# Transformer block with chunked attention, spatial gating and product-key expert layer

A Trainium2 kernel in raw Bass, and a series of changes to it. Each change is traced through the code, then its result is given.

The kernel gives each engine one hand-written instruction stream and orders the streams only by counting semaphores. After modulation, attention and the gated position mix, eight heads of product-key search run as a loop: the scalar engine splits the query weights and empties PSUM banks, the tensor engine forms queries and scores, the vector engine finds the top sixteen in `top16`, and gpsimd computes the low weight parts and weighs the hits. The search results become gate tiles in DRAM, and a second loop then streams the expert tiles, with `down`, `up`, `gate`, `gel` and `acts` in two slots and `uhi`, `ulo`, `ahi` and `alo` in two groups of two. A buffer is reused only after a wait that covers its last reader, directly or through another engine's count. The vector engine orders many of its dependent steps through `Chain`, which counts marked instructions on the semaphore `dve`.

## The inputs

The reference program's inputs, by name, type and shape:

~~~text
x: float32 [1, 512, 1024]
c: float32 [1, 1024]
w_ada: float32 [1, 1024, 6144]
b_ada: float32 [1, 6144]
g_pre_mix: float32 [1, 1024]
g_post_mix: float32 [1, 1024]
g_pre_ffn: float32 [1, 1024]
g_post_ffn: float32 [1, 1024]
w_in: float32 [1, 1024, 1792]
attn_sinks: float32 [1, 8]
sgu_norm: float32 [1, 512]
sgu_w: float32 [1, 4, 128, 128]
sgu_b: float32 [1, 4, 128]
w_out: float32 [1, 1024, 1024]
peer_query: float32 [1, 1024, 2048]
peer_keys: float32 [1, 8, 2, 128, 128]
peer_down: float32 [1, 16384, 1024]
peer_up: float32 [1, 16384, 1024]
~~~

## The kernel

This version passes the check below. Parts that the changes do not touch are left out, as marked.

~~~python
from contextlib import ExitStack
import concourse.bass as bass
from concourse import mybir
F32 = mybir.dt.float32
F32R = mybir.dt.float32r
U32 = mybir.dt.uint32
ALU = mybir.AluOpType
ACT = mybir.ActivationFunctionType
AXX = mybir.AxisListType.X
P = 128
D = 1024
T = 512
KT = D // P
NB = T // P
HEADS, KV_HEADS, HD = 8, 2, 64
CHUNK = 64
ATT = HEADS * HD
KVW = KV_HEADS * HD
SGU = D - ATT
GROUPS = SGU // P
IN_W = ATT + 2 * KVW + 2 * SGU
K_AT, V_AT = ATT, ATT + KVW
U_AT, SV_AT = ATT + 2 * KVW, ATT + 2 * KVW + SGU
PH = 8
TOPK = 16
KEYS = 128
TILES = KEYS
EPS = 1e-6
LOWEST = -3.0e38
ADA_COLUMN_A = [2, 3, 0, 1]
ADA_ROW_1 = [4, 5]
ADA_COLUMN_B = [8, 9, 6, 7]
ADA_ROW_2 = [10, 11]
ADA_ORDER = ADA_COLUMN_A + ADA_ROW_1 + ADA_COLUMN_B + ADA_ROW_2
ADA_SLOTS = 3
SH1, SC1, SH2, SC2 = 0, 8, 24, 32
ROW_C, ROW_B, ROW_G1, ROW_G2, ROWS = 0, 8, 56, 64, 72
Z_SV, Z_U, Z_K, Z_Q, Z_V, Z_VS, Z_JOBS = 0, 4, 8, 9, 13, 14, 15
Z_BANKS = [5, 6, 7, 1, 2, 3, 4]
HEAD_STEPS = 3 * 20 + 5
TB = 8
GROUP = 2
class Chain:
    def __init__(self, eng, sem):
        self.eng, self.sem, self.base, self.n = eng, sem, 0, 0
    def mark(self, ins):
        ins.then_inc(self.sem, 1)
        self.n += 1
    def wait(self):
        self.eng.wait_ge(self.sem, self.base + self.n)
    def link(self, ins):
        self.mark(ins)
        self.wait()
    def enter(self, turn, per_turn):
        self.before, self.per_turn = self.base + self.n, per_turn
        self.base, self.n = turn * per_turn + self.before, 0
    def leave(self, turns):
        assert self.n == self.per_turn, self.n
        self.base, self.n = self.before + turns * self.per_turn, 0
class Region:
    def __init__(self, nc, start, limit):
        self.nc, self.at, self.limit = nc, start, limit
    def __call__(self, name, shape, dt=F32):
        size = 4
        for n in shape:
            size *= n
        t = self.nc.alloc_sbuf_tensor_at(name, [P] + list(shape), dt, offset=self.at)
        self.at += -(-size // 32) * 32
        assert self.at <= self.limit, (name, self.at - self.limit)
        return t
def build_block(nc, x, c, w_ada, b_ada, g_pre_mix, g_post_mix, g_pre_ffn, g_post_ffn, w_in, attn_sinks,
                sgu_norm, sgu_w, sgu_b, w_out, peer_query, peer_keys, peer_down, peer_up, out):
    ctx = ExitStack()
    with ctx:
        def sem(name):
            return ctx.enter_context(nc.semaphore(name))
# ... lines 77 to 102 left out
        HTW = CHUNK + T
# ... lines 104 to 132 left out
        r = Region(nc, ada_at, limit)
        keys = r("keys", [2 * PH, P])
        wq = [r(f"wq{i}", [KT, P]) for i in range(2)]
        keysT = r("keysT", [2 * PH, P])
        wqhi = [r(f"wqhi{i}", [KT, P], F32R) for i in range(2)]
        wqlo = [r(f"wqlo{i}", [KT, P], F32R) for i in range(2)]
# ... lines 139 to 151 left out
        pairf = r("pairf", [2, NB, TOPK])
        best = r("best", [NB, PH, TOPK])
        bsum = r("bsum", [NB, PH])
        pick = r("pick", [3, NB, PH, TOPK])
        r = Region(nc, rest_at, w_in_at)
        pickT = r("pickT", [3, T])
# ... lines 158 to 175 left out
        bank = [ctx.enter_context(nc.psum_tensor(f"bank{i}", [P, 512], F32)) for i in range(8)]
        gates_dram = nc.dram_tensor("gates_dram", [TILES, KEYS, T], F32).ap()
# ... lines 178 to 186 left out
        def row(ap):
            return ap.broadcast_to([P] + list(ap.shape[1:]))
        def one(view, n):
            return view[bass.ds(n, 1)].rearrange("o p m -> (o p) m")
# ... lines 191 to 199 left out
        out_done = sem("out_done")
        ident_ok, zeros_ok = sem("ident_ok"), sem("zeros_ok")
        pe_rows, pe_wT, ada_used, pe_h1, pe_z = (sem(n) for n in ("pe_rows", "pe_wT", "ada_used", "pe_h1", "pe_z"))
        pe_s, pe_pt, pe_o, pe_sgu, pe_mix = (sem(n) for n in ("pe_s", "pe_pt", "pe_o", "pe_sgu", "pe_mix"))
        pe_keys, pe_h2, pe_q, pe_sc, pe_pick = (sem(n) for n in ("pe_keys", "pe_h2", "pe_q", "pe_sc", "pe_pick"))
        pe_g, pe_t, pe_d, pe_u = (sem(n) for n in ("pe_g", "pe_t", "pe_d", "pe_u"))
        act_silu, act_ss, act_root, act_h1, act_z, act_sv = (
            sem(n) for n in ("act_silu", "act_ss", "act_root", "act_h1", "act_z", "act_sv"))
        act_s, act_exp, act_pt, act_o = (sem(n) for n in ("act_s", "act_exp", "act_pt", "act_o"))
        act_keys, act_h2, act_wq, act_q, act_sc, act_gexp, act_pick, act_g = (
            sem(n) for n in ("act_keys", "act_h2", "act_wq", "act_q", "act_sc", "act_gexp", "act_pick", "act_g"))
        act_dhi, act_uhi, act_gelu, act_ahi = (sem(n) for n in ("act_dhi", "act_uhi", "act_gelu", "act_ahi"))
        dve = sem("dve")
        dve_c, dve_ms, dve_xn1, dve_mod, dve_h1, dve_wT = (
            sem(n) for n in ("dve_c", "dve_ms", "dve_xn1", "dve_mod", "dve_h1", "dve_wT"))
        dve_center, dve_vn, dve_sgu, dve_sub, dve_p, dve_gg = (
            sem(n) for n in ("dve_center", "dve_vn", "dve_sgu", "dve_sub", "dve_p", "dve_gg"))
        dve_mix, dve_x1, dve_xn2, dve_htmp, dve_h2 = (
            sem(n) for n in ("dve_mix", "dve_x1", "dve_xn2", "dve_htmp", "dve_h2"))
        dve_top, dve_pair, dve_sel, dve_bsub, dve_pick, dve_hot = (
            sem(n) for n in ("dve_top", "dve_pair", "dve_sel", "dve_bsub", "dve_pick", "dve_hot"))
        dve_dlo, dve_act, dve_alo, dve_y = (sem(n) for n in ("dve_dlo", "dve_act", "dve_alo", "dve_y"))
        pool_wq, pool_hit, pool_ulo, pool = (sem(n) for n in ("pool_wq", "pool_hit", "pool_ulo", "pool"))
        block = ctx.enter_context(nc.Block())
        @block.sync
        def _(sp):
# ... lines 226 to 229 left out
            def load_ada(n):
                q = ADA_ORDER[n]
                if n >= ADA_SLOTS:
                    sp.wait_ge(ada_used, n - ADA_SLOTS + 1)
                sp.dma_start(ada[n % ADA_SLOTS][:], ada_v[:, :, q * 512:q * 512 + 512]).then_inc(ada_in[n % ADA_SLOTS], 16)
# ... lines 235 to 257 left out
            def load_wq(h, s):
                sp.dma_start(wq[s][:], wq_v[:, :, bass.ds(h * 256 + s * P, P)]).then_inc(wq_in[s], 16)
            for s in range(2):
                load_wq(0, s)
            with sp.Fori(1, PH) as h:
                for s in range(2):
                    sp.wait_ge(act_wq, 2 * h - 1 + s)
# ... lines 265 to 272 left out
            def load_tile(n, s):
                sp.dma_start(down[s][:], one(down_v, n)).then_inc(down_in[s], 16)
                sp.dma_start(up[s][:], one(up_v, n)).then_inc(up_in[s], 16)
                sp.dma_start(gate[s][:], one(gates_dram, n)).then_inc(gate_in[s], 16)
            for s in range(2):
                load_tile(s, s)
            with sp.Fori(0, TILES // 2 - 1) as i:
                for s in range(2):
                    n = 2 * i + s
                    sp.wait_ge(pe_t, 2 * n + 2)
                    sp.dma_start(down[s][:], one(down_v, n + 2)).then_inc(down_in[s], 16)
                    sp.wait_ge(pool_ulo, n + 1)
                    sp.dma_start(up[s][:], one(up_v, n + 2)).then_inc(up_in[s], 16)
                    sp.wait_ge(dve_act, n + 1)
                    sp.dma_start(gate[s][:], one(gates_dram, n + 2)).then_inc(gate_in[s], 16)
            for b in range(NB):
                sp.wait_ge(dve_x1, NB + b + 1)
                sp.dma_start(out_v[b], x1[:, b, :]).then_inc(out_done, 16)
            sp.wait_ge(out_done, 16 * NB)
        @block.gpsimd
        def _(gp):
            gp.memset(ident[:], 0.0).then_inc(pool, 1)
            gp.iota(iota[:], pattern=[[1, P]], base=0, channel_multiplier=0,
                    allow_small_or_imprecise_dtypes=True).then_inc(ident_ok, 1)
            gp.wait_ge(pool, 1)
            gp.affine_select(out=ident[:], in_=ident[:], compare_op=ALU.not_equal, fill=1.0, base=0,
                             pattern=[[-1, P]], channel_multiplier=1).then_inc(ident_ok, 1)
            gp.wait_ge(ident_ok, 2)
            gp.memset(hT[:, :, 0:CHUNK], 0.0).then_inc(zeros_ok, 1)
            gp.wait_ge(zeros_ok, 1)
            gp.memset(kT[:, 0:CHUNK], 0.0).then_inc(zeros_ok, 1)
            gp.wait_ge(zeros_ok, 2)
            gp.memset(wT[CHUNK:P, :, 0:CHUNK], 0.0).then_inc(zeros_ok, 1)
            def split_wq(h):
                for s in range(2):
                    gp.wait_ge(act_wq, 2 * h + s + 1)
                    gp.tensor_tensor(wqlo[s][:], wq[s][:], wqhi[s][:].bitcast(F32), ALU.subtract).then_inc(pool_wq, 1)
            def weigh_hits(h):
                gp.wait_ge(dve_pair, 2 * h + 2)
                for s in range(2):
                    gp.tensor_tensor(hit[s][:], hit[s][:],
                                     topf[:, s].unsqueeze(2).broadcast_to([P, NB, TOPK, TOPK]),
                                     ALU.mult).then_inc(pool_hit, 1)
            split_wq(0)
            with gp.Fori(1, PH) as h:
                split_wq(h)
                weigh_hits(h - 1)
            weigh_hits(PH - 1)
            gp.wait_ge(stored[0], 16 * NB // 2)
            gp.wait_ge(stored[1], 16 * NB // 2)
            def split_up(i, g):
                for s in range(2):
                    n = 2 * i + s
                    gp.wait_ge(act_uhi, n + 1)
                    gp.tensor_tensor(ulo[g][s][:], up[s][:], uhi[g][s][:].bitcast(F32), ALU.subtract).then_inc(pool_ulo, 1)
            with gp.Fori(0, TILES // (2 * GROUP)) as i:
                for g in range(2):
                    split_up(2 * i + g, g)
        @block.scalar
        def _(act):
# ... lines 333 to 345 left out
            act.wait_ge(dve_mod, 1)
            act.wait_ge(zeros_ok, 3)
            for j in range(1, KT, 2):
                act.wait_ge(pe_h1, j + 1)
# ... lines 350 to 374 left out
            def scores_out(b):
                if b >= 2:
                    act.wait_ge(pe_pt, 2 * b - 2)
                for s in range(2):
                    act.wait_ge(pe_s, 2 * b + s + 1)
                    act.activation(s_sb[b % 2][:, 4 * s:4 * s + 4, :].rearrange("p h k -> p (h k)"),
                                   bank[1 + s][:], ACT.Copy).then_inc(act_s, 1)
            def exps(b):
                act.wait_ge(dve_sub, 2 * b + 2)
                flat = s_sb[b % 2][:].rearrange("p h k -> p (h k)")
                act.activation(flat, flat, ACT.Exp).then_inc(act_exp, 1)
                act.activation(asink[:], asink[:], ACT.Exp).then_inc(act_exp, 1)
            def transposed_out(b):
                if b >= 2:
                    act.wait_ge(pe_o, b - 1)
                for s in range(2):
                    act.wait_ge(pe_pt, 2 * b + s + 1)
                    act.activation(pT[b % 2][:, 4 * s:4 * s + 4, :].rearrange("p h k -> p (h k)"),
                                   bank[3 + s][:], ACT.Copy).then_inc(act_pt, 1)
# ... lines 394 to 402 left out
                act.activation(catT[:, 0:4, b * P:(b + 1) * P],
                               bank[5][:].rearrange("p (h q) -> p h q", h=4), ACT.Copy).then_inc(act_o, 1)
            for b in range(NB):
                for s in range(2):
                    act.wait_ge(pe_mix, 2 * b + s + 1)
                    act.activation(xn2[:, b, s * 512:s * 512 + 512], bank[1 + 2 * (b % 2) + s][:], ACT.Square,
                                   accum_out=ssq[:, 8 + 2 * b + s:9 + 2 * b + s]).then_inc(act_ss, 1)
                act.wait_ge(dve_ms, 3 + 2 * b)
                act.activation(root[:, 8 + b:9 + b], ssq[:, 16 + b:17 + b], ACT.Sqrt).then_inc(act_root, 1)
                act.wait_ge(dve_x1, b + 1)
                act.activation(xn2[:, b, :], x1[:, b, :], ACT.Square, accum_out=ssq[:, 20 + b:21 + b]).then_inc(act_ss, 1)
                act.wait_ge(dve_ms, 4 + 2 * b)
                act.activation(root[:, 12 + b:13 + b], ssq[:, 20 + b:21 + b], ACT.Sqrt).then_inc(act_root, 1)
            for m in range(4):
                act.wait_ge(pe_keys, m + 1)
                act.activation(keysT[:, 4 * m:4 * m + 4, :].rearrange("p n k -> p (n k)"), bank[5 + m % 2][:],
                               ACT.Copy).then_inc(act_keys, 1)
            for j in range(KT):
                act.wait_ge(dve_htmp, j + 1)
                act.activation(h2hi[:, j, :], htmp[j % 2][:], ACT.Copy).then_inc(act_h2, 1)
            def head(h, first=False):
                for s in range(2):
                    act.wait_ge(wq_in[s], 16 * h + 16)
                    if not first:
                        act.wait_ge(pe_q, 2 * h)
                    act.activation(wqhi[s][:], wq[s][:], ACT.Copy).then_inc(act_wq, 1)
                for s in range(2):
                    act.wait_ge(pe_q, 2 * h + s + 1)
                    if not first:
                        act.wait_ge(pe_sc, 2 * h)
                    act.activation(pqT[s][:], bank[1 + s][:], ACT.Copy).then_inc(act_q, 1)
                for s in range(2):
                    act.wait_ge(pe_sc, 2 * h + s + 1)
                    if not first:
                        act.wait_ge(dve_top, h)
                    act.activation(score[s][:].rearrange("p b k -> p (b k)"), bank[3 + s][:],
                                   ACT.Copy).then_inc(act_sc, 1)
            head(0, first=True)
            with act.Fori(1, PH) as h:
                head(h)
            act.wait_ge(dve_bsub, 1)
            act.activation(best[:].rearrange("p b h k -> p (b h k)"),
                           pick[:, 2].rearrange("p b h k -> p (b h k)"), ACT.Exp).then_inc(act_gexp, 1)
            for k in range(3):
                act.wait_ge(pe_pick, k + 1)
                act.activation(pickT[:, k, :], bank[5 + k][:], ACT.Copy).then_inc(act_pick, 1)
            for b in range(NB):
                if b >= 2:
                    act.wait_ge(stored[b % 2], 16)
                with act.Fori(0, P // (2 * TB)) as i:
                    for u in range(2):
                        for s in range(2):
                            act.wait_ge(pe_g, b * 32 + 4 * i + 2 * u + s + 1)
                            act.activation(
                                stage[b % 2][:, :, bass.ds(i * (2 * TB) + u * TB + 4 * s, 4)].rearrange("p i t -> p t i"),
                                bank[1 + 2 * u + s][:].rearrange("p (t i) -> p t i", t=4),
                                ACT.Copy).then_inc(act_g, 1)
            for s in range(2):
                act.wait_ge(stored[s], 16 * NB // 2)
            def down_hi(n, s):
                for k in range(2):
                    act.wait_ge(pe_t, 2 * n + k + 1)
                    act.activation(dhi[s][:, 4 * k:4 * k + 4, :].rearrange("p k e -> p (k e)"), bank[k][:],
                                   ACT.Copy).then_inc(act_dhi, 1)
            def tile(i, g, s, first=False, second=False, last=False):
                n = 2 * i + s
                if not last:
                    down_hi(n + 1, 1 - s)
                if not first and not second:
                    act.wait_ge(pe_u, 8 * (i - 1))
                act.wait_ge(up_in[s], 16 * i + 16)
                act.activation(uhi[g][s][:], up[s][:], ACT.Copy).then_inc(act_uhi, 1)
                act.wait_ge(pe_d, n + 1)
                if not first:
                    act.wait_ge(dve_act, n - 1)
                act.activation(gel[s][:], bank[2 + s][:], ACT.Gelu).then_inc(act_gelu, 1)
                act.wait_ge(dve_act, n + 1)
                act.activation(ahi[g][s][:], acts[s][:], ACT.Copy).then_inc(act_ahi, 1)
            down_hi(0, 0)
            for g in range(2):
                for s in range(2):
                    tile(g, g, s, first=g == 0, second=g == 1)
            with act.Fori(1, TILES // 4 - 1) as i:
                for g in range(2):
                    for s in range(2):
                        tile(2 * i + g, g, s)
            for g in range(2):
                for s in range(2):
                    tile(TILES // 2 - 2 + g, g, s, last=g == 1 and s == 1)
            for b in range(NB):
                act.wait_ge(dve_y, 8 * (TILES // 2))
                act.activation(junk[:], y[:, b, :], ACT.Square, accum_out=ssq[:, 24 + b:25 + b]).then_inc(act_ss, 1)
                act.wait_ge(act_ss, NB + 3 * NB + b + 1)
            act.wait_ge(dve_ms, 3 + 2 * NB)
            act.activation(root[:, 16:20], ssq[:, 24:28], ACT.Sqrt).then_inc(act_root, 1)
        @block.vector
        def _(ve):
            ch = Chain(ve, dve)
            def mean_square(dst, src, width):
                return ve.tensor_scalar(dst, src, 1.0 / width, EPS, ALU.mult, ALU.add)
            ve.wait_ge(pe_rows, 1)
            ch.link(ve.tensor_copy(columns[:], bank[7][:, 0:ROWS]))
            ch.link(ve.tensor_copy(c_col[:], columns[:, 0:KT]))
            ve.tensor_copy(c_bc[:], c_col[:].unsqueeze(2).broadcast_to([P, KT, P])).then_inc(dve_c, 1)
            ve.wait_ge(zeros_ok, 3)
            ve.wait_ge(pe_wT, 1)
            got = bank[6][:].rearrange("p (g i) -> p g i", g=GROUPS)
# ... lines 510 to 517 left out
            def add_bias(first):
                ch.mark(ve.tensor_tensor(modc[:, first:first + KT], bank[0][:, first:first + KT],
                                         columns[:, ROW_B + first:ROW_B + first + KT], ALU.add))
            def make_scale(dst, first, row_g):
                return ve.scalar_tensor_tensor(out=dst[:], in0=modc[:, first:first + KT], scalar=1.0,
                                               in1=columns[:, row_g:row_g + KT], op0=ALU.add, op1=ALU.mult)
# ... lines 524 to 545 left out
            def softmax_front(b):
                s = s_sb[b % 2]
                ve.wait_ge(act_s, 2 * b + 2)
                if b == 0:
                    ch.link(ve.memset(s[0:CHUNK, :, 0:CHUNK], LOWEST))
                ch.link(ve.tensor_reduce(out=amax[:], in_=s[:], axis=AXX, op=ALU.max))
                ch.link(ve.tensor_tensor(amax[:], amax[:], sinks[:], ALU.max))
                ve.tensor_tensor(asink[:], sinks[:], amax[:], ALU.subtract).then_inc(dve_sub, 1)
                ve.tensor_tensor(s[:], s[:], amax[:].unsqueeze(2).broadcast_to([P, HEADS, P]),
                                 ALU.subtract).then_inc(dve_sub, 1)
            def softmax_back(b):
                s = s_sb[b % 2]
                ve.wait_ge(act_exp, 2 * b + 2)
                ch.link(ve.tensor_reduce(out=asum[:], in_=s[:], axis=AXX, op=ALU.add))
                ch.link(ve.tensor_tensor(asum[:], asum[:], asink[:], ALU.add))
                ch.link(ve.reciprocal(asum[:], asum[:]))
                ve.tensor_tensor(s[:], s[:], asum[:].unsqueeze(2).broadcast_to([P, HEADS, P]), ALU.mult).then_inc(dve_p, 1)
            def spatial(g):
                ve.wait_ge(pe_sgu, g + 1)
                dst = catT[:, 4 + g, :]
                ch.link(ve.tensor_tensor(dst.rearrange("p (b i) -> p b i", b=NB),
                                         bank[6][:].rearrange("p (b i) -> p b i", b=NB),
                                         sgub[:, g].unsqueeze(1).broadcast_to([P, NB, P]), ALU.add))
                ve.tensor_tensor(dst, dst, uT[:, g, :], ALU.mult).then_inc(dve_sgu, 1)
            def gate_half(n, gg, gp, s):
                ve.wait_ge(ada_used, n + 1)
                part = gg[:, s * 512:s * 512 + 512]
                ch.link(ve.tensor_tensor(part, bank[7][:], part, ALU.add))
                ve.wait_ge(gp_in, 32)
                ve.tensor_tensor(part, part, gp[:, s * 512:s * 512 + 512], ALU.mult).then_inc(dve_gg, 1)
            softmax_front(0)
            spatial(0)
# ... lines 578 to 598 left out
                    half = slice(s * 512, s * 512 + 512)
                    ve.scalar_tensor_tensor(out=xn2[:, b, half], in0=bank[1 + 2 * (b % 2) + s][:],
                                            scalar=root[:, 8 + b:9 + b], in1=gg1[:, half],
                                            op0=ALU.mult, op1=ALU.mult).then_inc(dve_mix, 1)
                ve.wait_ge(dve_mix, 2 * b + 2)
                ve.tensor_tensor(x1[:, b, :], x1[:, b, :], xn2[:, b, :], ALU.add).then_inc(dve_x1, 1)
                ve.wait_ge(act_ss, NB + 3 * b + 3)
                mean_square(ssq[:, 20 + b:21 + b], ssq[:, 20 + b:21 + b], D).then_inc(dve_ms, 1)
                ve.wait_ge(act_root, 4 + 2 * b)
                ch.link(ve.reciprocal(root[:, 12 + b:13 + b], root[:, 12 + b:13 + b]))
                ve.tensor_scalar(xn2[:, b, :], x1[:, b, :], root[:, 12 + b:13 + b], None, ALU.mult).then_inc(dve_xn2, 1)
            gate_half(10, gg2, gp2, 0)
            gate_half(11, gg2, gp2, 1)
            add_bias(SC2)
            add_bias(SH2)
            ch.wait()
            ch.link(make_scale(scale2, SC2, ROW_G2))
            for j in range(KT + 1):
                if j < KT:
                    ve.wait_ge(pe_h2, j + 1)
                    if j >= 2:
                        ve.wait_ge(dve_h2, j - 1)
                    ve.tensor_scalar(htmp[j % 2][:], bank[1 + j % 4][:], scale2[:, j:j + 1],
                                     modc[:, SH2 + j:SH2 + j + 1], ALU.mult, ALU.add).then_inc(dve_htmp, 1)
                if j >= 1:
                    ve.wait_ge(act_h2, j)
                    ve.tensor_tensor(h2lo[:, j - 1, :], htmp[(j - 1) % 2][:], h2hi[:, j - 1, :].bitcast(F32),
                                     ALU.subtract).then_inc(dve_h2, 1)
            def stand_alone():
                ve.nop(nofuse=True)
            def top16(values, found, places):
                for half in range(2):
                    k = slice(8 * half, 8 * half + 8)
                    stand_alone()
                    for b in range(NB):
                        ch.mark(ve.max(found(b)[:, k], values(b)))
                    ch.wait()
                    stand_alone()
                    for b in range(NB):
                        ch.mark(ve.max_index(places(b)[:, k], found(b)[:, k], values(b)))
                    if half == 0:
                        ch.wait()
                        stand_alone()
                        for b in range(NB):
                            ch.mark(ve.match_replace(out=values(b), in_to_replace=found(b)[:, k], in_values=values(b),
                                                     imm_value=LOWEST))
                        ch.wait()
            def halves(h, first=False):
                for s in range(2):
                    ve.wait_ge(act_sc, 2 * h + s + 1)
                    top16(lambda b: score[s][:, b, :], lambda b: top[:, s, b, :], lambda b: topi[:, s, b, :])
                ch.wait()
                if not first:
                    ve.wait_ge(pool_hit, 2 * h)
                ve.tensor_copy(topf[:], topi[:]).then_inc(dve_top, 1)
            def sums(h):
                ve.wait_ge(dve_top, h + 1)
                ch.link(ve.tensor_tensor(cand[:], top[:, 0].unsqueeze(3).broadcast_to([P, NB, TOPK, TOPK]),
                                         top[:, 1].unsqueeze(2).broadcast_to([P, NB, TOPK, TOPK]), ALU.add))
                top16(lambda b: cand[:, b].rearrange("p i j -> p (i j)"), lambda b: bests[:, b, :],
                      lambda b: besti[:, b, :])
                ch.wait()
                ch.mark(ve.tensor_copy(best[:, :, bass.ds(h, 1), :].rearrange("p b o k -> p b (o k)"), bests[:]))
# ... lines 662 to 669 left out
            def select(h):
                ve.wait_ge(pool_hit, 2 * h + 2)
                for s in range(2):
                    ve.tensor_reduce(out=pick[:, s, :, bass.ds(h, 1), :].rearrange("p b o k -> p b (o k)"),
                                     in_=hit[s][:], axis=AXX, op=ALU.add).then_inc(dve_sel, 1)
            halves(0, first=True)
            sums(0)
            with ve.Fori(1, PH) as h:
                ch.enter(h - 1, HEAD_STEPS)
                halves(h)
                select(h - 1)
                sums(h)
                ch.leave(PH - 1)
            select(PH - 1)
            first = best[:, :, :, 0:1].broadcast_to([P, NB, PH, TOPK])
            ve.tensor_tensor(pick[:, 2], best[:], first, ALU.subtract).then_inc(dve_bsub, 1)
            ve.wait_ge(act_gexp, 1)
            ch.link(ve.tensor_reduce(out=bsum[:], in_=best[:], axis=AXX, op=ALU.add))
            ch.link(ve.reciprocal(bsum[:], bsum[:]))
            ve.tensor_tensor(pick[:, 2], best[:], bsum[:].unsqueeze(3).broadcast_to([P, NB, PH, TOPK]),
                             ALU.mult).then_inc(dve_pick, 1)
            ve.wait_ge(act_pick, 3)
            def hot_rows(m, u):
                tokens = bass.ds(m * TB, TB)
                ve.tensor_tensor(onehot2[u][:], iota[:].unsqueeze(1).broadcast_to([P, TB, KEYS]),
                                 pickT[:, 1, tokens].unsqueeze(2).broadcast_to([P, TB, KEYS]), ALU.is_equal).then_inc(dve_hot, 1)
                for k in range(TB):
                    ve.tensor_scalar(gated1[u][:, k, :], iota[:], pickT[:, 0, bass.ds(m * TB + k, 1)],
                                     pickT[:, 2, bass.ds(m * TB + k, 1)], ALU.is_equal, ALU.mult).then_inc(dve_hot, 1)
            for u in range(2):
                hot_rows(u, u)
            with ve.Fori(1, T // (2 * TB)) as i:
                for u in range(2):
                    ve.wait_ge(pe_g, 4 * i + 2 * u - 2)
# ... lines 704 to 707 left out
            def down_lo(n, s):
                if n is not None:
                    ve.wait_ge(pe_d, n - 1)
                for k in range(2):
                    ve.wait_ge(act_dhi, 2 * (0 if n is None else n) + k + 1)
                    part = slice(4 * k, 4 * k + 4)
                    ve.tensor_tensor(dlo[s][:, part, :].rearrange("p k e -> p (k e)"), bank[k][:],
                                     dhi[s][:, part, :].rearrange("p k e -> p (k e)").bitcast(F32),
                                     ALU.subtract).then_inc(dve_dlo, 1)
            def add_y(i, q):
                ve.wait_ge(pe_u, 8 * i + q + 1)
                part = y[:, q // 2, (q % 2) * 512:(q % 2) * 512 + 512]
                ve.tensor_tensor(part, part, bank[4 + q % 4][:], ALU.add).then_inc(dve_y, 1)
            def tile(i, g, s, first=False, last=False):
                n = 2 * i + s
                if not last:
                    down_lo(n + 1, 1 - s)
                if not first:
                    for q in range(4 * s, 4 * s + 4):
                        add_y(i - 1, q)
                ve.wait_ge(act_gelu, n + 1)
                ve.wait_ge(gate_in[s], 16 * i + 16)
                if not first:
                    ve.wait_ge(dve_alo, n - 1)
                ve.tensor_tensor(acts[s][:], gel[s][:], gate[s][:], ALU.mult).then_inc(dve_act, 1)
                ve.wait_ge(act_ahi, n + 1)
                ve.tensor_tensor(alo[g][s][:], acts[s][:], ahi[g][s][:].bitcast(F32), ALU.subtract).then_inc(dve_alo, 1)
            down_lo(None, 0)
            for g in range(2):
                for s in range(2):
                    tile(g, g, s, first=g == 0)
            with ve.Fori(1, TILES // 4 - 1) as i:
                for g in range(2):
                    for s in range(2):
                        tile(2 * i + g, g, s)
            for g in range(2):
                for s in range(2):
                    tile(TILES // 2 - 2 + g, g, s, last=g == 1 and s == 1)
            for q in range(8):
                add_y(TILES // 2 - 1, q)
            ve.wait_ge(act_ss, NB + 3 * NB + NB)
            mean_square(ssq[:, 24:28], ssq[:, 24:28], D).then_inc(dve_ms, 1)
            ve.wait_ge(act_root, 2 + 2 * NB + 1)
            ch.link(ve.reciprocal(root[:, 16:20], root[:, 16:20]))
# ... lines 752 to 757 left out
        def _(pe):
            pe.wait_ge(act_silu, 1)
            pe.wait_ge(ident_ok, 2)
            pe.transpose(bank[7][:, 0:ROWS], rows[0:ROWS, :], ident[0:ROWS, 0:ROWS]).then_inc(pe_rows, 1)
            pe.wait_ge(misc_in, 16 * 6)
# ... lines 763 to 766 left out
            def ada_wait(n):
                pe.wait_ge(ada_in[n % ADA_SLOTS], 16 * (n // ADA_SLOTS + 1))
            def ada_columns(n):
                ada_wait(n)
                for j in range(4):
                    col = 4 * ADA_ORDER[n] + j
                    for k in range(KT):
                        last = pe.matmul(bank[0][:, col:col + 1], ada[n % ADA_SLOTS][:, k, j * P:(j + 1) * P],
                                         c_col[:, k:k + 1], start=k == 0, stop=k == KT - 1)
                last.then_inc(ada_used, 1)
            def ada_row(n):
                ada_wait(n)
                for k in range(KT):
                    last = pe.matmul(bank[7][:], c_bc[:, k, :], ada[n % ADA_SLOTS][:, k, :], start=k == 0, stop=k == KT - 1)
                last.then_inc(ada_used, 1)
# ... lines 782 to 819 left out
            def scores(b):
                if b >= 1:
                    pe.wait_ge(act_s, 2 * b)
                for s in range(2):
                    side = slice(s * HD, (s + 1) * HD)
                    for j in range(4):
                        for q in range(2):
                            at = b * P + q * CHUNK
                            last = pe.matmul(bank[1 + s][q * CHUNK:(q + 1) * CHUNK, j * P:(j + 1) * P],
                                             qT[side, j, at:at + CHUNK], kT[side, at:at + P], start=True, stop=True)
                    last.then_inc(pe_s, 1)
            def transpose_probs(b):
                pe.wait_ge(dve_p, b + 1)
                if b >= 1:
                    pe.wait_ge(act_pt, 2 * b)
                for s in range(2):
                    for j in range(4):
                        last = pe.transpose(bank[3 + s][:, j * P:(j + 1) * P], s_sb[b % 2][:, 4 * s + j, :], ident[:])
                    last.then_inc(pe_pt, 1)
            def attend(b):
                pe.wait_ge(act_pt, 2 * b + 2)
                if b >= 1:
                    pe.wait_ge(act_o, b)
                for h in range(HEADS):
                    for q in range(2):
                        last = pe.matmul(bank[5][(h % 2) * HD:(h % 2 + 1) * HD, (h // 2) * P + q * CHUNK:(h // 2) * P + (q + 1) * CHUNK],
                                         (v if q else vs)[:, b, (h // 4) * HD:(h // 4 + 1) * HD],
                                         pT[b % 2][:, h, q * CHUNK:(q + 1) * CHUNK], start=True, stop=True)
                last.then_inc(pe_o, 1)
            def mix_positions(g):
                pe.wait_ge(dve_vn, NB)
                if g >= 1:
                    pe.wait_ge(dve_sgu, g)
                for b in range(NB):
                    last = pe.matmul(bank[6][:, b * P:(b + 1) * P], sv[:, b, g * P:(g + 1) * P], wT[:, g, :],
                                     start=True, stop=True)
                last.then_inc(pe_sgu, 1)
            pe.wait_ge(act_z, Z_JOBS)
# ... lines 858 to 892 left out
            ada_row(10)
            pe.wait_ge(dve_gg, 3)
            ada_row(11)
            pe.wait_ge(keys_in, 16)
            for m in range(4):
                if m >= 2:
                    pe.wait_ge(act_keys, m - 1)
                for k in range(4):
                    last = pe.transpose(bank[5 + m % 2][:, k * P:(k + 1) * P], keys[:, 4 * m + k, :], ident[:])
                last.then_inc(pe_keys, 1)
            pe.wait_ge(dve_xn2, NB)
            for j in range(KT):
                if j >= 4:
                    pe.wait_ge(dve_htmp, j - 3)
                for b in range(NB):
                    last = pe.transpose(bank[1 + j % 4][:, b * P:(b + 1) * P], xn2[:, b, j * P:(j + 1) * P], ident[:])
                last.then_inc(pe_h2, 1)
            pe.wait_ge(act_h2, KT)
            pe.wait_ge(dve_h2, KT)
            pe.wait_ge(act_keys, 4)
            def head(h, first=False):
                for s in range(2):
                    pe.wait_ge(act_wq, 2 * h + s + 1)
                    pe.wait_ge(pool_wq, 2 * h + s + 1)
                    for k in range(KT):
                        pe.matmul(bank[1 + s][:], wqhi[s][:, k, :], h2hi[:, k, :], start=k == 0, stop=False)
                        pe.matmul(bank[1 + s][:], wqhi[s][:, k, :], h2lo[:, k, :], start=False, stop=False)
                        last = pe.matmul(bank[1 + s][:], wqlo[s][:, k, :], h2hi[:, k, :], start=False, stop=k == KT - 1)
                    last.then_inc(pe_q, 1)
                for s in range(2):
                    pe.wait_ge(act_q, 2 * h + s + 1)
                    if not first:
                        pe.wait_ge(act_sc, 2 * h)
                    for b in range(NB):
                        last = pe.matmul(bank[3 + s][:, b * P:(b + 1) * P], pqT[s][:, b * P:(b + 1) * P],
                                         keysT[:, bass.ds(2 * h + s, 1), :].rearrange("p o k -> p (o k)"),
                                         start=True, stop=True)
                    last.then_inc(pe_sc, 1)
            head(0, first=True)
            with pe.Fori(1, PH) as h:
                head(h)
            pe.wait_ge(dve_pick, 1)
            pe.wait_ge(dve_sel, 2 * PH)
            for k in range(3):
                for b in range(NB):
                    last = pe.transpose(bank[5 + k][:, b * P:(b + 1) * P], pick[:, k, b].rearrange("p h k -> p (h k)"), ident[:])
                last.then_inc(pe_pick, 1)
            def gate_products(m, u, first=False):
                pe.wait_ge(dve_hot, 9 * m + 9)
                for s in range(2):
                    if not first:
                        pe.wait_ge(act_g, 2 * m + s - 3)
                    for k in range(4):
                        last = pe.matmul(bank[1 + 2 * u + s][:, k * P:(k + 1) * P], onehot2[u][:, 4 * s + k, :],
                                         gated1[u][:, 4 * s + k, :], start=True, stop=True)
                    last.then_inc(pe_g, 1)
            for u in range(2):
                gate_products(u, u, first=True)
            with pe.Fori(1, T // (2 * TB)) as i:
                for u in range(2):
                    gate_products(2 * i + u, u)
            def transpose_down(n, s, first=False):
                pe.wait_ge(down_in[s], 8 * (n - s) + 16)
                for k in range(2):
                    if not first:
                        pe.wait_ge(dve_dlo, 2 * n + k - 1)
                    for q in range(4):
                        at = (4 * k + q) * P
                        last = pe.transpose(bank[k][:, q * P:(q + 1) * P], down[s][:, at:at + P], ident[:])
                    last.then_inc(pe_t, 1)
            def multiply_down(n, s, first=False):
                pe.wait_ge(dve_dlo, 2 * n + 2)
                if not first:
                    pe.wait_ge(act_gelu, n - 1)
                for k in range(KT):
                    pe.matmul(bank[2 + s][:], dhi[s][:, k, :], h2hi[:, k, :], start=k == 0, stop=False)
                    pe.matmul(bank[2 + s][:], dhi[s][:, k, :], h2lo[:, k, :], start=False, stop=False)
                    last = pe.matmul(bank[2 + s][:], dlo[s][:, k, :], h2hi[:, k, :], start=False, stop=k == KT - 1)
                last.then_inc(pe_d, 1)
            def multiply_up(i, g, q, first=False):
                if q < 4 and not first:
                    pe.wait_ge(dve_y, 8 * i + q - 3)
                elif q >= 4:
                    pe.wait_ge(dve_y, 8 * i + q - 3)
                rows_, half = slice((q // 2) * P, (q // 2 + 1) * P), slice((q % 2) * 512, (q % 2) * 512 + 512)
                for s in range(GROUP):
                    pe.matmul(bank[4 + q % 4][:], ahi[g][s][:, rows_], uhi[g][s][:, half], start=s == 0, stop=False)
                    pe.matmul(bank[4 + q % 4][:], ahi[g][s][:, rows_], ulo[g][s][:, half], start=False, stop=False)
                    last = pe.matmul(bank[4 + q % 4][:], alo[g][s][:, rows_], uhi[g][s][:, half],
                                     start=False, stop=s == GROUP - 1)
                last.then_inc(pe_u, 1)
            def group_ready(i):
                pe.wait_ge(dve_alo, 2 * i + 2)
                pe.wait_ge(pool_ulo, 2 * i + 2)
            def tile(i, g, s, first=False, second=False, last=False):
                n = 2 * i + s
                if not last:
                    transpose_down(n + 1, 1 - s)
                multiply_down(n, s, first=first)
                if not first:
                    if s == 0:
                        group_ready(i - 1)
                    for q in range(4 * s, 4 * s + 4):
                        multiply_up(i - 1, 1 - g, q, first=second)
            transpose_down(0, 0, first=True)
            for g in range(2):
                for s in range(2):
                    tile(g, g, s, first=g == 0, second=g == 1)
            with pe.Fori(1, TILES // 4 - 1) as i:
                for g in range(2):
                    for s in range(2):
                        tile(2 * i + g, g, s)
            for g in range(2):
                for s in range(2):
                    tile(TILES // 2 - 2 + g, g, s, last=g == 1 and s == 1)
            group_ready(TILES // 2 - 1)
            for q in range(8):
                multiply_up(TILES // 2 - 1, 1, q)
_INS = ["x", "c", "w_ada", "b_ada", "g_pre_mix", "g_post_mix", "g_pre_ffn", "g_post_ffn", "w_in", "attn_sinks",
        "sgu_norm", "sgu_w", "sgu_b", "w_out", "peer_query", "peer_keys", "peer_down", "peer_up"]
def kernel(**inputs):
    import numpy as np
    import concourse.bacc as bacc
    from concourse.bass_utils import run_bass_kernel_spmd
    nc = bacc.Bacc("TRN2", target_bir_lowering=False, num_devices=1)
    arrays = {f"in_{n}": np.ascontiguousarray(inputs[n]) for n in _INS}
    args = [nc.dram_tensor(n, a.shape, mybir.dt.from_np(a.dtype), kind="ExternalInput").ap() for n, a in arrays.items()]
    result = nc.dram_tensor("out_x", arrays["in_x"].shape, F32, kind="ExternalOutput").ap()
    build_block(nc, *args, result)
    ran = run_bass_kernel_spmd(nc, [arrays], core_ids=[0])
    return ran.results[0]["out_x"]
~~~

## The check

Each version is built for the chip and then run in the instruction-level simulator with its race detector on. The run must end, and the outputs must be finite and agree with the reference within bounds. A version can fail by a data race (a PSUM bank conflict among them), a semaphore race, a deadlock, NaN or inf, wrong values, a read of memory that it has not written, or a refusal by the build. The simulator fills memory that was never written with NaN and refuses most reads of bytes that still belong to an earlier tile.

## Change 1, to the kernel above

~~~diff
--- before.py
+++ after.py
@@ -420,26 +420,22 @@
             for j in range(KT):
                 act.wait_ge(dve_htmp, j + 1)
                 act.activation(h2hi[:, j, :], htmp[j % 2][:], ACT.Copy).then_inc(act_h2, 1)
-            def head(h, first=False):
+            def split_wq(h):
                 for s in range(2):
                     act.wait_ge(wq_in[s], 16 * h + 16)
-                    if not first:
-                        act.wait_ge(pe_q, 2 * h)
+                    act.wait_ge(pe_q, 2 * h)
                     act.activation(wqhi[s][:], wq[s][:], ACT.Copy).then_inc(act_wq, 1)
+            with act.Fori(0, PH) as h:
+                split_wq(h)
                 for s in range(2):
                     act.wait_ge(pe_q, 2 * h + s + 1)
-                    if not first:
-                        act.wait_ge(pe_sc, 2 * h)
+                    act.wait_ge(pe_sc, 2 * h)
                     act.activation(pqT[s][:], bank[1 + s][:], ACT.Copy).then_inc(act_q, 1)
                 for s in range(2):
                     act.wait_ge(pe_sc, 2 * h + s + 1)
-                    if not first:
-                        act.wait_ge(dve_top, h)
+                    act.wait_ge(dve_top, h)
                     act.activation(score[s][:].rearrange("p b k -> p (b k)"), bank[3 + s][:],
                                    ACT.Copy).then_inc(act_sc, 1)
-            head(0, first=True)
-            with act.Fori(1, PH) as h:
-                head(h)
             act.wait_ge(dve_bsub, 1)
             act.activation(best[:].rearrange("p b h k -> p (b h k)"),
                            pick[:, 2].rearrange("p b h k -> p (b h k)"), ACT.Exp).then_inc(act_gexp, 1)
@@ -464,11 +460,11 @@
                     act.wait_ge(pe_t, 2 * n + k + 1)
                     act.activation(dhi[s][:, 4 * k:4 * k + 4, :].rearrange("p k e -> p (k e)"), bank[k][:],
                                    ACT.Copy).then_inc(act_dhi, 1)
-            def tile(i, g, s, first=False, second=False, last=False):
+            def tile(i, g, s, first=False, last=False):
                 n = 2 * i + s
                 if not last:
                     down_hi(n + 1, 1 - s)
-                if not first and not second:
+                if not first:
                     act.wait_ge(pe_u, 8 * (i - 1))
                 act.wait_ge(up_in[s], 16 * i + 16)
                 act.activation(uhi[g][s][:], up[s][:], ACT.Copy).then_inc(act_uhi, 1)
@@ -481,7 +477,7 @@
             down_hi(0, 0)
             for g in range(2):
                 for s in range(2):
-                    tile(g, g, s, first=g == 0, second=g == 1)
+                    tile(g, g, s, first=g == 0)
             with act.Fori(1, TILES // 4 - 1) as i:
                 for g in range(2):
                     for s in range(2):
@@ -910,7 +906,7 @@
             pe.wait_ge(act_h2, KT)
             pe.wait_ge(dve_h2, KT)
             pe.wait_ge(act_keys, 4)
-            def head(h, first=False):
+            with pe.Fori(0, PH) as h:
                 for s in range(2):
                     pe.wait_ge(act_wq, 2 * h + s + 1)
                     pe.wait_ge(pool_wq, 2 * h + s + 1)
@@ -921,16 +917,12 @@
                     last.then_inc(pe_q, 1)
                 for s in range(2):
                     pe.wait_ge(act_q, 2 * h + s + 1)
-                    if not first:
-                        pe.wait_ge(act_sc, 2 * h)
+                    pe.wait_ge(act_sc, 2 * h)
                     for b in range(NB):
                         last = pe.matmul(bank[3 + s][:, b * P:(b + 1) * P], pqT[s][:, b * P:(b + 1) * P],
                                          keysT[:, bass.ds(2 * h + s, 1), :].rearrange("p o k -> p (o k)"),
                                          start=True, stop=True)
                     last.then_inc(pe_sc, 1)
-            head(0, first=True)
-            with pe.Fori(1, PH) as h:
-                head(h)
             pe.wait_ge(dve_pick, 1)
             pe.wait_ge(dve_sel, 2 * PH)
             for k in range(3):
~~~

The change runs the scalar and tensor engines' per-head code in loops that start at head 0 with every wait unconditional, and drops the `second` exemption from the scalar `tile`. Two things are to be checked: whether every wait on `pe_q`, `pe_sc`, `dve_top` and `act_sc` can be met at `h` = 0, and whether the `pe_u` wait in the second group can be met before any `multiply_up`.

At `h` = 0 the scalar loop waits for `pe_q` >= `2 * h`, `pe_sc` >= `2 * h` and `dve_top` >= `h`, and the tensor loop waits for `act_sc` >= `2 * h`. All four thresholds are 0, which a counter starting at 0 meets at once. The other waits form a line: the `wqhi` copies raise `act_wq` to 2, gpsimd raises `pool_wq` to 2, the query matmuls raise `pe_q` to 2, the `pqT` copies raise `act_q` to 2, the key products raise `pe_sc` to 2, and the `score` copies raise `act_sc` to 2. At `h` >= 1 the thresholds `2 * h` and `h` are what heads 0 to `h` - 1 have added. Both loops make `PH` turns, so every wait can be met.

In the second group the scalar engine calls `tile(1, 1, s)`, and `8 * (i - 1)` is 0, so that wait needs no `multiply_up`. Group 2 waits for 8, which the tensor engine raises by `multiply_up(0, 0, q)` for eight `q` during its own `tile(1, 1, s)`. Those products read group 0 only, so no scalar `tile` of group 2 is needed for them.

Verdict: it passes the check.

Result: the version passed the check.

## Change 2, on top of change 1

~~~diff
--- before.py
+++ after.py
@@ -634,7 +634,6 @@
                         ch.mark(ve.max_index(places(b)[:, k], found(b)[:, k], values(b)))
                     if half == 0:
                         ch.wait()
-                        stand_alone()
                         for b in range(NB):
                             ch.mark(ve.match_replace(out=values(b), in_to_replace=found(b)[:, k], in_values=values(b),
                                                      imm_value=LOWEST))
@@ -724,7 +723,7 @@
                 ve.wait_ge(act_gelu, n + 1)
                 ve.wait_ge(gate_in[s], 16 * i + 16)
                 if not first:
-                    ve.wait_ge(dve_alo, n - 1)
+                    ve.wait_ge(act_ahi, n - 1)
                 ve.tensor_tensor(acts[s][:], gel[s][:], gate[s][:], ALU.mult).then_inc(dve_act, 1)
                 ve.wait_ge(act_ahi, n + 1)
                 ve.tensor_tensor(alo[g][s][:], acts[s][:], ahi[g][s][:].bitcast(F32), ALU.subtract).then_inc(dve_alo, 1)
~~~

The change removes the `stand_alone()` nop before `match_replace` in `top16`, and makes the vector `tile` wait on `act_ahi` instead of `dve_alo` before it rewrites `acts[s]`. Two things are to be checked: whether `match_replace` may directly follow `ch.wait()` and still start after every `max_index` has finished, and whether all earlier reads of `acts[s]`, the `alo` subtraction included, precede the rewrite.

In half 0 of `top16` each of the four `max_index` instructions is passed to `ch.mark`, which adds 1 to `dve` when the instruction completes. `ch.wait()` then waits for `self.base + self.n`, the total of all marks so far, so it passes only after all four. The removed `ve.nop(nofuse=True)` has no operand and no mark; the Trainium skill, on the page "VectorE: DVE Perf Modes", lists a `NOP` among instructions that the sequencer handles alone. The wait itself still stands in front of `match_replace`, which therefore starts after every `max_index`.

`acts[s]` at tile `n` was last filled at tile `n - 2`. The scalar copy that read it raised `act_ahi` to `n - 1`, which is the new threshold. For the `alo` subtraction, the vector `tile` first runs `add_y(i - 1, q)`, which waits for `pe_u` >= `8 * (i - 1) + q + 1`. The tensor engine issues those products behind `group_ready(i - 1)`, which waits for `dve_alo` >= `2 * i`. The subtraction needs `n - 1`, which is `2 * i - 1` or `2 * i`. Both readers have finished before the rewrite.

Verdict: it passes the check.

Result: the version passed the check.

## Change 3, on top of change 2

~~~diff
--- before.py
+++ after.py
@@ -612,8 +612,6 @@
             for j in range(KT + 1):
                 if j < KT:
                     ve.wait_ge(pe_h2, j + 1)
-                    if j >= 2:
-                        ve.wait_ge(dve_h2, j - 1)
                     ve.tensor_scalar(htmp[j % 2][:], bank[1 + j % 4][:], scale2[:, j:j + 1],
                                      modc[:, SH2 + j:SH2 + j + 1], ALU.mult, ALU.add).then_inc(dve_htmp, 1)
                 if j >= 1:
@@ -634,6 +632,7 @@
                         ch.mark(ve.max_index(places(b)[:, k], found(b)[:, k], values(b)))
                     if half == 0:
                         ch.wait()
+                        stand_alone()
                         for b in range(NB):
                             ch.mark(ve.match_replace(out=values(b), in_to_replace=found(b)[:, k], in_values=values(b),
                                                      imm_value=LOWEST))
~~~

The change removes the vector engine's wait on `dve_h2` before `htmp[j % 2]` is rewritten, and puts the `stand_alone()` nop back before `match_replace`. Two things are to be checked: whether both readers of `htmp[j % 2]`, the scalar copy and the vector subtraction into `h2lo`, are ordered before the rewrite, and whether the nop leaves `match_replace` ordered after `max_index`.

`htmp[0]` is written at `j` = 0 and again at `j` = 2. Its readers are the scalar copy into `h2hi[:, 0, :]`, which raises `act_h2` to 1, and the vector subtraction into `h2lo[:, 0, :]`, issued in turn `j` = 1. That subtraction waits for `act_h2` >= 1, so the scalar reader is finished by then. Between the subtraction and the rewrite stands only `ve.wait_ge(pe_h2, j + 1)`, here 3. The tensor engine reaches 3 from `dve_xn2` >= `NB`, since its `dve_htmp` wait begins at `j` = 4. Through `act_h2` the vector engine knows only that the first `htmp[0]` write is complete, and that write precedes the subtraction.

The Trainium skill, on the page "VectorE: DVE Perf Modes", calls the flush between Vector ops no visibility fence and says that an op which is not held starts earlier. The `tensor_scalar` at `j` = 2 thus writes `htmp[0]` with nothing ordering it behind the subtraction's read.

In `top16`, `ch.wait()` counts the four `max_index` marks and the nop follows it, so `match_replace` is ordered. The unordered rewrite of `htmp[0]` is a data race.

Verdict: it fails with a data race.

Result: the version failed with a data race.

~~~text
RaceCondition: Single-core race (core 0)
WRITE(htmp0_103) without proper synchronization with prior op READ(htmp0_103) which is DVE instruction #120, but this WRITE is only synchronized with DVE instructions through #118.
Prior Instruction I-1288 : DVE TensorTensor wait:S[act_h2]>=1 out=[dt.float32r@h2lo_61_set:[[4096, 128], [1, 512]]] in=[dt.float32@htmp0_103_set:[[512, 128], [1, 512]], dt.float32@h2hi_60_set:[[4096, 128], [1, 512]]] op=AluOpType.subtract  update:S[dve_h2]++1
[cut]
~~~

## Change 4, to the kernel above

~~~diff
--- before.py
+++ after.py
@@ -728,7 +728,7 @@
                 ve.wait_ge(act_gelu, n + 1)
                 ve.wait_ge(gate_in[s], 16 * i + 16)
                 if not first:
-                    ve.wait_ge(dve_alo, n - 1)
+                    ve.wait_ge(act_ahi, n - 1)
                 ve.tensor_tensor(acts[s][:], gel[s][:], gate[s][:], ALU.mult).then_inc(dve_act, 1)
                 ve.wait_ge(act_ahi, n + 1)
                 ve.tensor_tensor(alo[g][s][:], acts[s][:], ahi[g][s][:].bitcast(F32), ALU.subtract).then_inc(dve_alo, 1)
~~~

The change makes the vector `tile` wait for `act_ahi` rather than `dve_alo` to reach `n - 1` before it rewrites `acts[s]`. Two things are to be checked: whether the vector engine's own `alo` subtraction two tiles earlier has read `acts[s]` before the rewrite, and whether the scalar copy into `ahi` that read the same buffer is covered by the `act_ahi` count.

At tile `n` = `2 * i + s` with `i` >= 1, the earlier `alo` subtraction on `acts[s]` belongs to tile `n - 2` and raised `dve_alo` to `n - 1`. Ahead of the rewrite the vector `tile` runs `add_y(i - 1, q)`, with `q` from 0 for `s` = 0 and from 4 for `s` = 1, and each call waits for `pe_u` >= `8 * (i - 1) + q + 1`. The tensor engine issues `multiply_up(i - 1, 1 - g, q)` only behind `group_ready(i - 1)`, which waits for `dve_alo` >= `2 * (i - 1) + 2`, that is `2 * i`. The needed count `n - 1` is `2 * i - 1` for `s` = 0 and `2 * i` for `s` = 1. The subtraction has therefore completed before the rewrite. With `i` = 0, `first` is set and `acts[s]` is filled for the first time in the tile loop.

The scalar engine copies `acts[s]` into `ahi[g][s]` once per tile and adds 1 to `act_ahi`. The copy of tile `n - 2` brings it to `n - 1`, exactly the new threshold. That count was already waited for ahead of the subtraction in tile `n - 2`, so it cannot block.

Verdict: it passes the check.

Result: the version passed the check.
